# A change to a kernel

A Trainium2 kernel in raw Bass. Each change is traced through the code before it is run; then its result is given, and at the end why.

## The inputs

From the reference program:

~~~python
D_MODEL = 2048
BATCH = 1
SEQ = 256
DEPTH = 2
MEM_LEN = 256
DN_HEADS = 8
DN_HEAD_DIM = 128
DN_WIDTH = DN_HEADS * DN_HEAD_DIM
DN_CONV = 4
DN_CHUNK = 64
CV_WIDTH = D_MODEL // 2
CV_KERNEL = 31
SB_HEADS = 16
SB_HEAD_DIM = D_MODEL // SB_HEADS
SB_WIDTH = SB_HEADS * SB_HEAD_DIM
SB_BLOCK = 128
MEM_HEADS = 4
MEM_HEAD_DIM = D_MODEL // 8
MEM_WIDTH = MEM_HEADS * MEM_HEAD_DIM
N_EVEN = (DEPTH + 1) // 2
N_ODD = DEPTH // 2
EVEN_IN = 3 * DN_WIDTH + DN_WIDTH + 2 * DN_HEADS + 2 * CV_WIDTH + CV_WIDTH + 2 * MEM_WIDTH
EVEN_MIX = DN_WIDTH + CV_WIDTH + MEM_WIDTH
ODD_IN = 3 * SB_WIDTH + SB_WIDTH + 2 * MEM_WIDTH
ODD_MIX = SB_WIDTH + MEM_WIDTH
EPS = 1e-6
kernel_name = "hybrid_deltanet_conformer_stickbreak_memory"
_drawn_inputs = setup_inputs
def setup_inputs(seed: int = 0) -> dict:
    key = jax.random.key(seed)
    ks = jax.random.split(key, 24)
    f32 = jnp.float32
    nrm = lambda k, shape, scale: jax.random.normal(k, shape, f32) * scale
    gain = lambda k, shape: 1.0 + 0.05 * jax.random.normal(k, shape, f32)
    dt = jnp.exp(jax.random.uniform(ks[9], (N_EVEN, DN_HEADS), f32,
                                    math.log(1e-3), math.log(1e-1)))
    return {
        "x": nrm(ks[0], (BATCH, SEQ, D_MODEL), 1.0),
        "mem": nrm(ks[1], (BATCH, MEM_LEN, D_MODEL), 1.0),
        "mem_norm_g": gain(ks[2], (D_MODEL,)),
        "w_mem_kv": nrm(ks[3], (D_MODEL, 2 * MEM_WIDTH), D_MODEL ** -0.5),
        "mem_k_norm_g": gain(ks[4], (MEM_HEAD_DIM,)),
        "ev_norm_g": gain(ks[5], (N_EVEN, D_MODEL)),
        "ev_w_in": nrm(ks[6], (N_EVEN, D_MODEL, EVEN_IN), D_MODEL ** -0.5),
        "ev_conv_qkv": nrm(ks[7], (N_EVEN, DN_CONV, 3 * DN_WIDTH), DN_CONV ** -0.5),
        "ev_a_log": jnp.log(jax.random.uniform(ks[8], (N_EVEN, DN_HEADS), f32, 1.0, 16.0)),
        "ev_dt_bias": dt + jnp.log(-jnp.expm1(-dt)),
        "ev_dn_norm_g": gain(ks[10], (N_EVEN, DN_HEAD_DIM)),
        "ev_dw_w": nrm(ks[11], (N_EVEN, CV_KERNEL, CV_WIDTH), CV_KERNEL ** -0.5),
        "ev_dw_b": nrm(ks[12], (N_EVEN, CV_WIDTH), 0.02),
        "ev_ln_g": gain(ks[13], (N_EVEN, CV_WIDTH)),
        "ev_ln_b": nrm(ks[14], (N_EVEN, CV_WIDTH), 0.02),
        "ev_q_norm_m": gain(ks[15], (N_EVEN, MEM_HEAD_DIM)),
        "ev_w_out": nrm(ks[16], (N_EVEN, EVEN_MIX, D_MODEL), EVEN_MIX ** -0.5),
        "od_norm_g": gain(ks[17], (N_ODD, D_MODEL)),
        "od_w_in": nrm(ks[18], (N_ODD, D_MODEL, ODD_IN), D_MODEL ** -0.5),
        "od_q_norm_c": gain(ks[19], (N_ODD, SB_HEAD_DIM)),
        "od_k_norm_c": gain(ks[20], (N_ODD, SB_HEAD_DIM)),
        "od_q_norm_m": gain(ks[21], (N_ODD, MEM_HEAD_DIM)),
        "od_w_out": nrm(ks[22], (N_ODD, ODD_MIX, D_MODEL), ODD_MIX ** -0.5),
    }
def setup_inputs(seed=0):
    import zlib
    import numpy as np
    out = dict(_drawn_inputs(seed))
    spreads = {}
    factors = {'mem_norm_g': 8.0,
     'mem_k_norm_g': 8.0,
     'ev_dn_norm_g': 2.912,
     'ev_dw_b': 6.547,
     'ev_ln_g': 4.456,
     'ev_ln_b': 8.0,
     'ev_q_norm_m': 8.0,
     'od_q_norm_c': 25.932,
     'od_k_norm_c': 24.667,
     'od_q_norm_m': 8.0}
    for name, (base, spread) in spreads.items():
        noise = np.random.default_rng([zlib.crc32(name.encode()), seed]).standard_normal(out[name].shape)
        drawn = base * np.exp(spread * noise) if base else spread * noise
        out[name] = __import__('jax').numpy.asarray(drawn.astype(out[name].dtype))
    for name, factor in factors.items():
        out[name] = (out[name] * factor).astype(out[name].dtype)
    return out
~~~

## The kernel

This version passes the check below. Parts that the changes do not touch are left out, as marked.

~~~python
import math
import concourse.bass as bass
from concourse import mybir
from contextlib import ExitStack
F32 = mybir.dt.float32
F32R = mybir.dt.float32r
BF16 = mybir.dt.bfloat16
ALU = mybir.AluOpType
ACT = mybir.ActivationFunctionType
AX = mybir.AxisListType
D = 2048
S = 256
T = 2
KT = D // 128
DNW, CVW, MW, SBW = 1024, 1024, 1024, 2048
H_DN, H_MEM, H_SB = 8, 4, 16
# ... lines 17 to 19 left out
Q0, K0, V0, ZA0, BA0 = 0, DNW, 2 * DNW, 3 * DNW, 4 * DNW
GA0 = BA0 + 2 * H_DN
# ... lines 22 to 25 left out
JOBS = []
def _jobs():
    for g in range(2):
        for base in (Q0, K0, V0, GA0, GB0, ZA0):
            JOBS.append(("ev_in", 0, base + 512 * g, KT, 0))
    for c0 in (ZB0, ZB0 + 512, QM0, QM0 + 512, ZM0, ZM0 + 512):
        JOBS.append(("ev_in", 0, c0, KT, 0))
# ... lines 33 to 47 left out
F_OA, F_MEM, F_OB, F_OM, F_H, F_ODD = 16, 24, 40, 48, 56, 72
_jobs()
J_ZB, J_QM, J_ZM, J_OA, J_MEM, J_OB, J_OM, J_ODIN, J_ODOUT = 12, 14, 16, 18, 22, 26, 30, 34, 54
ADDED = [j for j in range(len(JOBS)) if JOBS[j][0] in ("ev_out", "od_out")]
COPIED = [j for j in range(len(JOBS)) if j not in ADDED]
CH0 = []
_n = 0
for _j in JOBS:
    CH0.append(_n)
    _n += _j[3] // 2
CH0.append(_n)
NCH = _n
JOB_OF = [j for j in range(len(JOBS)) for _ in range(JOBS[j][3] // 2)]
LOW, HIGH = list(range(8)), list(range(8, 16))
SLOT = 6 * (LOW + HIGH)
def fills_of(j):
    return range(JOBS[j][4], JOBS[j][4] + JOBS[j][3])
LAST_CHUNK = {}
for _j in range(len(JOBS)):
    for _i, _f in enumerate(fills_of(_j)):
        LAST_CHUNK[_f] = CH0[_j] + _i // 2 + 1
def chunks_before_fill(n):
    before = [m for m in range(n) if SLOT[m] == SLOT[n]]
    return LAST_CHUNK[before[-1]] if before else 0
VEC = [("ev_norm_g", 16), ("mem_norm_g", 16), ("od_norm_g", 16), ("mem_k_norm_g", 2), ("ev_q_norm_m", 2),
       ("od_q_norm_m", 2), ("ev_dn_norm_g", 1), ("od_q_norm_c", 1), ("od_k_norm_c", 1), ("ev_dw_b", 8),
       ("ev_ln_g", 8), ("ev_ln_b", 8)]
VCOL = {}
_n = 0
for _name, _c in VEC:
    VCOL[_name] = _n
    _n += _c
NVEC = _n
V_CONV = 128
# ... lines 82 to 88 stand in the diff
PSLOT.update({J_MEM: 0, J_MEM + 1: 1})
PSLOT.update({j: (j - J_ODIN) % 4 for j in range(J_ODIN, J_ODOUT)})
J_Q, J_K, J_V, J_GLU, J_ZA = (0, 6), (1, 7), (2, 8), (3, 9), (5, 11)
def make_plan(last_job):
    placed = []
    def stream(k, pos, items):
        for step, cost in items:
            if step == "at":
                pos = max(pos, cost)
                continue
            if step == "wait":
                pos += cost
                continue
            placed.append((int(pos), k, len(placed), step))
            pos += cost
        return pos
    def after(j):
        return CH0[j + 1] + 3
    def deltanet(g):
        h0 = 4 * g
        s = []
        for h in range(h0, h0 + 4):
            s += [(("dnT", h), .2), (("dnC", h), 1.2), (("dnS", h), .9), (("dnU", h), DN_STEP - 2.1)]
            s += [(("dnB", h - 1), .1)] if h > h0 else []
        s += [("wait", 1), (("dnB", h0 + 3), 1), (("dnV", g), 2), (("dnR", g), 2.2)]
        s += [(("dnG", h), 1) for h in range(h0, h0 + 4)]
        a, b = 2 * g, 2 * g + 1
        s += [("wait", .5), (("d4x", 7 * a), 1)]
        for l in range(7):
            s += [(("d4y", 7 * a + l), 0), (("d4x", 7 * b + l), 1 if l else 1.6)]
            s += [(("d4y", 7 * b + l), 0 if l < 6 else 1)] + ([(("d4x", 7 * a + l + 1), 1)] if l < 6 else [])
        for n in range(11):
            now = [("d5" + "abcde"[n - 2 * q], h0 + q) for q in range(4) if 0 <= n - 2 * q < 5]
            s += [(st, 0) for st in now[:-1]] + [(now[-1], 1)]
# ... lines 123 to 133 stand in the diff
    p = stream(1, after(J_V[0]), work)
    stream(1, p, last)
    work, last = deltanet(1)
    start = max(int(p) + 2, after(J_V[1]))
    p = stream(1, start, work)
    for g in range(2):
        stream(1, after(J_ZA[g]) - 1, [(("za", g), 0)])
    inverted = p - 11
    stream(3, p, [(("mload", b), 1.5) for b in range(4)])
    oa = stream(1, p, last)
    stream(3, oa, [(("xload", b), 1.5) for b in range(4)])
    conv = [(("glu", 0), 1)] + [(("gT", ct), 1) for ct in range(4)]
    conv += [(("conv", q), CONV_STEP[0]) for q in range(26)] + [("at", start + 15)]
    conv += [(("conv", q), CONV_STEP[1]) for q in range(26, 32)]
    conv += [("at", after(J_GLU[1] + 1)), (("glu", 1), 1)] + [(("gT", ct), 1) for ct in range(4, 8)]
    conv += [(("conv", q), CONV_STEP[2]) for q in range(32, 64)]
    p = stream(2, after(J_GLU[0] + 1), conv)
    stream(3, max(after(J_ZB + 1), int(inverted) + 1), [(("zT", n), 1) for n in range(8)])
    p = stream(2, p, [(("lnm", 0), 2)])
    p = int(p) + 1
    stream(2, p, [(("lnv", ct), 0) for ct in range(8)])
    p = stream(2, p, [(("lnr", 0), 4)])
    q = stream(3, max(after(J_ZM), oa, p), [(("zT", n), 1) for n in range(8, 12)])
    q = stream(3, max(after(J_ZM + 1), q), [(("zT", n), 1) for n in range(12, 16)])
    p = stream(2, q, [(("lno", ct), .8) for ct in range(8)])
    stream(4, oa + 1, [(("mqs", i), 1) for i in range(2)])
    p = stream(4, after(J_MEM) + 1, [(("mks", 0), 4.5)] + [(("mkT", dt), .5) for dt in range(4)])
    p = stream(4, after(J_MEM + 1), [(("mks", 1), 2.5)] + [(("mkT", dt), .5) for dt in range(4, 8)])
    p = stream(4, p, [(("mqT", dt), .5) for dt in range(8)])
# ... lines 163 to 208 left out
    if last_job < len(JOBS):
        stop = plan.index(("evac", last_job - 1)) + 1
        plan = [q for q in plan[:stop] if not (q[0] in ("chunk", "split") and q[1] >= CH0[last_job])
                and not (q[0] == "xt" and q[1] >= F_H)]
    return plan
def prog(nc, x, mem, vecs, w, a_log, dt_bias, out, last_job=len(JOBS)):
    plan = make_plan(last_job)
    jobs = JOBS[:last_job]
    nch = CH0[last_job]
    ctx = ExitStack()
    with ctx:
        def sb(name, shape, dt=F32):
            return ctx.enter_context(nc.sbuf_tensor(name, shape, dt))
        def sem(name):
            return ctx.enter_context(nc.semaphore(name))
        raw = sb("raw", [128, RAWS, 2, 512])
        whi = sb("whi", [128, RING, 2, 512], F32R)
        wlo = sb("wlo", [128, RING, 2, 512], F32R)
        xhi = sb("xhi", [128, 16, S], F32R)
        xlo = sb("xlo", [128, 16, S], F32R)
        hid = sb("hid", [128, T, D])
# ... lines 230 to 234 left out
        ident = sb("ident", [128, 128])
# ... lines 236 to 246 left out
        alog = sb("alog", [128, H_DN])
        dtb = sb("dtb", [128, H_DN])
# ... lines 249 to 272 left out
        flat = hid[:, :, :].rearrange("p t d -> p (t d)")
        pflat = proj[:, :, :, :].rearrange("p a t n -> p (a t n)")
        cflat = cvr[:, :, :].rearrange("p a s -> p (a s)")
        mflat = mix[:, :, :].rearrange("p a s -> p (a s)")
        ykqv = reg[:, 0:3072].rearrange("p (h c s) -> p h c s", h=4, c=3)
        ofx = reg[:, 3072:4096].rearrange("p (a m n) -> p a m n", a=2, m=4)
        tok = flat[:, 0:1536].rearrange("p (h c n) -> p h c n", h=4, c=3)
        aq = flat[:, 1536:3584].rearrange("p (m c n) -> p m c n", m=8, c=2)
        dw = [v.rearrange("p (c n) -> p c n", c=4) for v in (flat[:, 3584:4096], scr[:, 512:1024])]
        tinv = mflat[:, 12 * S:16 * S].rearrange("p (a m n) -> p a m n", a=2, m=4)
        tinvt = mflat[:, 4 * S:8 * S].rearrange("p (a m n) -> p a m n", a=2, m=4)
        za = mflat[:, 16 * S:24 * S].rearrange("p (t n) -> p t n", t=T)
        level = mflat[:, 8 * S:8 * S + 896].rearrange("p (l n) -> p l n", l=7)
        memx = reg[:, :].rearrange("p (t d) -> p t d", t=T)
        kmt = reg[:, 0:2048].rearrange("p (a s) -> p a s", a=8)
        vm = reg[:, 2048:4096].rearrange("p (t n) -> p t n", t=T)
        qmt = [v[:, 0:2048].rearrange("p (a s) -> p a s", a=8) for v in (pflat, cflat)]
        prob = scr[:, 0:512].rearrange("p (t m) -> p t m", t=T)
        probt = scr[:, 512:1024].rearrange("p (m s) -> p m s", m=2)
        qk = cflat[:, 0:2048].rearrange("p (a c s) -> p a c s", a=4, c=2)
        wts = cflat[:, 2048:2432]
        absz = scr[:, 0:384]
        spz = scr[:, 512:896]
        beyond, valid = mflat[:, 21 * S:21 * S + 384], mflat[:, 21 * S + 384:24 * S]
        vrow = pflat[:, 0:512].rearrange("p (a n) -> p a n", a=4)
        wba = reg[:, 0:256].rearrange("p (k n) -> p k n", k=16)
        bar = reg[0:2 * H_DN, 256:512]
        bah = whi[:, RING - 1, 0, 0:256].rearrange("p (k n) -> p k n", k=16)
        bal = wlo[:, RING - 1, 0, 0:256].rearrange("p (k n) -> p k n", k=16)
        def psum(name):
            return ctx.enter_context(nc.psum_tensor(name, [128, 512], F32))
        pj = [[psum(f"job{a}{t}") for t in range(T)] for a in range(2)]
        M = [psum(f"mixer{i}") for i in range(4)]
# ... lines 306 to 312 stand in the diff
        s_out = sem("output_stored")
        s_hi = sem("chunk_high_parts")
        s_lo = sem("chunk_remainders")
        s_pe = sem("chunks_multiplied")
        s_evA = sem("job_results_copied")
        s_evD = sem("job_results_added")
        s_xp = sem("rows_transposed")
        s_xh = sem("fill_high_parts")
        s_xl = sem("fill_remainders")
        s_const = sem("constants_made")
        s_vp = sem("vectors_transposed")
        s_vt = sem("vectors_copied")
        s_ss = sem("row_squares_summed")
        s_ms = sem("row_mean_squares")
        s_rstd = sem("row_rstd")
        s_wbh = sem("ba_weights_high")
        s_wbl = sem("ba_weights_low")
        s_bap = sem("ba_multiplied")
        s_bac = sem("ba_rows_copied")
        s_batp = sem("ba_transposed")
        s_ba = sem("ba_copied")
        s_baA = sem("ba_scalar_steps")
        s_baD = sem("ba_vector_steps")
        s_gcp = sem("decays_summed")
        s_gc = sem("decays_copied")
        s_zat = sem("za_tanh")
        s_za = sem("za_gates")
        s_dnT = sem("dn_qkv_transposed")
        s_tap = sem("dn_last_tap")
        s_cv4 = sem("dn_other_taps")
# ... lines 343 to 459 left out
        def read(step, i):
            par = (i // 7) % 2
            return {"first": (s_vt, 1), "vec": (s_vt, 2), "xt": (s_xl, i + 1), "ba": (s_bac, 1), "bat": (s_ba, 1), "bas": (s_gc, 1),
# ... lines 463 to 518 left out
            return n - F_OA if n < F_MEM else n - F_OB + 8 if n < F_H else n - F_ODD
        def mix_ready(n):
            kt, odd = mix_tile(n), n >= F_H
            if odd and kt < 16:
                return s_sbo, kt + 1
            if kt < 8:
                return s_mixa, kt + 1
            if kt < 16:
                return s_mixb, kt - 7
            return s_mao, 8 * odd + kt - 15
        def halves(m, par, l):
            return m[:, par, :, :].rearrange("p m n -> p (m n)").rearrange("p (b c r) -> p b c r", c=2, r=1 << l)
        def dn_source(c):
            return (M[0][:, S:2 * S], M[0][:, 0:S], M[1][:, 0:S])[c]
        def dn_tile(h, c):
            return (8 + h, h, 16 + h)[c]
        mm = nc.tensor.matmul
        act = nc.scalar.activation
        vec = nc.vector
        MQJOB = [J_QM, J_QM + 1, J_ODIN + 16, J_ODIN + 17, J_MEM, J_MEM + 1]
        MQSLOT = [2, 3, 0, 1, 0, 1]
        order = {0: 1, 1: 2, 4: 3, 5: 4, 2: 5, 3: 6}
        block = ctx.enter_context(nc.Block())
        @block.sync
        def _(sp):
            def load_chunk(c):
                j = JOB_OF[c]
                name, r0, c0, _, _ = JOBS[j]
                r = r0 + 256 * (c - CH0[j])
                if c >= RAWS:
# ... lines 549 to 567 stand in the diff
                j = last_job - 4 + b
                sp.wait_ge(*evac_done(j))
                sp.dma_start(out[:, 512 * b:512 * b + 512].rearrange("(t p) d -> p t d", p=128),
                             hid[:, :, 512 * b:512 * b + 512]).then_inc(s_out, 16)
                stores += 16
            sp.wait_ge(s_out, stores)
        @block.gpsimd
        def _(gp):
            own = [0]
            def link(ins):
                own[0] += 1
                ins.then_inc(s_poolq, 1)
                gp.wait_ge(s_poolq, own[0])
            def keep(t, pattern, base, mult, op, fill):
                link(nc.gpsimd.affine_select(out=t, in_=t, compare_op=op, fill=fill, base=base,
                                             pattern=pattern, channel_multiplier=mult))
            link(nc.gpsimd.memset(ident[:, :], 0.0))
            nc.gpsimd.affine_select(out=ident[:, :], in_=ident[:, :], compare_op=ALU.not_equal, fill=1.0, base=0,
                                    pattern=[[-1, 128]], channel_multiplier=1).then_inc(s_const, 1)
            for t, v in ((identb, 0.0), (ones, 1.0), (upto, 1.0), (mhalf, -0.5)):
                link(nc.gpsimd.memset(t[:, :], v))
            link(nc.gpsimd.memset(shut[:, :, :], 0.0))
            link(nc.gpsimd.memset(level, 0.0))
            keep(identb[:, :], [[-1, 128]], 0, 1, ALU.not_equal, 1.0)
            keep(upto[:, :], [[1, 128]], 0, -1, ALU.is_ge, 0.0)
            keep(shut[:, 0, :], [[1, 128]], 0, -1, ALU.is_gt, NEG)
            keep(shut[:, 1, :], [[1, 128]], 0, -1, ALU.is_ge, NEG)
            for l in range(7):
                h = 1 << l
                nb = 64 // h
# ... lines 598 to 605 left out
            def do_rstd(src):
                gp.wait_ge(s_ms, src + 1)
                power(rstd[:, src, :], ssq[:, src, :], T, s_rstd)
# ... lines 609 to 640 left out
            def do_sbk(_):
                gp.wait_ge(s_xl, F_H)
# ... lines 643 to 662 left out
        def _(sc):
# ... lines 664 to 668 left out
            def split(c):
                sc.wait_ge(s_raw[c % RAWS], 16 * (c // RAWS + 1))
                if c >= RING:
                    sc.wait_ge(s_pe, c - RING + 1)
                if c == 2 * RING - 1:
                    sc.wait_ge(s_bap, 1)
                act(whi[:, c % RING, :, :], raw[:, c % RAWS, :, :], ACT.Copy).then_inc(s_hi, 1)
            def do_vec(_):
# ... lines 677 to 682 left out
                act(qgain[:, :], gain("od_q_norm_c", 0), ACT.Copy, scale=128.0 ** -0.5)
            def do_evac(j):
                if j in ADDED:
                    return
                src = 0 if j < J_OA else 1 if j < J_OB else 2
                sc.wait_ge(s_rstd, src + 1)
                sc.wait_ge(s_pe, CH0[j + 1])
                if j in PSLOT:
                    for q in slot_jobs(j):
                        sc.wait_ge(*q)
                else:
                    sc.wait_ge(s_ss, 2)
                for t in range(T):
                    if j in PSLOT:
                        dst = proj[:, PSLOT[j], t, :]
                    else:
                        dst = vm[:, t, 512 * (j - J_MEM - 2):512 * (j - J_MEM - 2) + 512]
                    ins = act(dst, pj[j % 2][t][:, :], ACT.Copy, scale=rstd[:, src, t:t + 1])
                ins.then_inc(evac_done(j)[0], 1)
            def fill_wait(n):
                if chunks_before_fill(n):
                    sc.wait_ge(s_pe, chunks_before_fill(n))
            def do_xt(n):
                sc.wait_ge(s_xp, turned(n))
                fill_wait(n)
                act(xhi[:, SLOT[n], :], M[banks("xt", n)[0]][:, 0:S], ACT.Copy, scale=xt_gain(n)).then_inc(s_xh, 1)
            def do_mf(n):
                sc.wait_ge(*mix_ready(n))
                fill_wait(n)
# ... lines 712 to 718 stand in the diff
                    sc.wait_ge(s_zp, 16)
                else:
                    sc.wait_ge(*evac_done(J_ODIN - 1))
                    sc.wait_ge(s_scp, 4)
                o = 0 if src == 1 else 2048
                link(act(pflat[:, 0:2048], (memx if src == 1 else hid)[:, 0, :], ACT.Square, accum_out=ssq[:, src, 0:1]))
                ins = act(pflat[:, o:o + 2048], (memx if src == 1 else hid)[:, 1, :], ACT.Square, accum_out=ssq[:, src, 1:2])
                ins.then_inc(s_ss, 1)
            def do_baw(_):
                sc.wait_ge(s_small, 48)
                sc.wait_ge(s_pe, RING)
                act(bah, wba, ACT.Copy).then_inc(s_wbh, 1)
            def do_ba(_):
                sc.wait_ge(s_bap, 1)
                act(bar, M[0][0:16, 0:S], ACT.Copy).then_inc(s_bac, 1)
            def do_bat(_):
                sc.wait_ge(s_batp, 1)
                sc.wait_ge(s_rstd, 1)
                for t in range(T):
                    ins = act(ba[:, t, :], M[1][:, 16 * t:16 * t + 16], ACT.Copy, scale=rstd[:, 0, t:t + 1])
                ins.then_inc(s_ba, 1)
                sc.wait_ge(s_ba, 1)
                act(beta[:, :, :], ba[:, :, 0:H_DN], ACT.Tanh, scale=0.5).then_inc(s_baA, 1)
                link(act(alog[:, :], alog[:, :], ACT.Exp))
                sc.wait_ge(s_baD, 1)
                link(act(ge[:, :, :], gu[:, :, :], ACT.Abs))
                link(act(ge[:, :, :], ge[:, :, :], ACT.Exp, scale=-1.0))
                sc.wait_ge(s_baD, 2)
                act(ge[:, :, :], ge[:, :, :], ACT.Ln, bias=1.0)
                act(lnb[:, :, :], beta[:, :, :], ACT.Ln).then_inc(s_baA, 1)
# ... lines 749 to 824 left out
            def do_lnm(_):
# ... lines 826 to 833 left out
            def do_lnr(_):
# ... lines 835 to 841 left out
            def do_zT(n):
# ... lines 843 to 849 left out
                elif n == 16:
                    sc.wait_ge(s_xl, F_OM)
                elif n == 32:
                    sc.wait_ge(s_xl, F_H)
# ... lines 854 to 904 left out
            def do_tab(_):
# ... lines 906 to 910 left out
                else:
                    sc.wait_ge(s_mixb, 8)
                act(qk[:, h % 4, 0, :], M[0][:, 0:S], ACT.Copy, scale=qgain[:, 0:1])
                act(qk[:, h % 4, 1, :], M[0][:, S:2 * S], ACT.Copy, scale=gain("od_k_norm_c", 0)).then_inc(s_sbT, 1)
            def do_sbz(h):
                sc.wait_ge(s_sbzp, h + 1)
                sc.wait_ge(s_sbr, 2 * (h // 4) + 2)
                if h:
                    sc.wait_ge(s_sbar, h)
                link(act(absz, M[1][:, 0:384], ACT.Abs))
                link(act(absz, absz, ACT.Exp, scale=-1.0))
                act(absz, absz, ACT.Ln, bias=1.0).then_inc(s_sbA, 1)
            def do_sbe(h):
                sc.wait_ge(s_sbar, h + 1)
                act(spz, spz, ACT.Exp).then_inc(s_sbE, 1)
            def do_mload(b):
                sc.wait_ge(s_5cp, 8)
                sc.wait_ge(s_5dp, 8)
                sc.dma_start(memx[:, :, 512 * b:512 * b + 512],
                             mem[:, 512 * b:512 * b + 512].rearrange("(t p) d -> p t d", p=128)).then_inc(s_min, 16)
            def do_xload(b):
                sc.wait_ge(s_mixa, 8)
                sc.dma_start(hid[:, :, 512 * b:512 * b + 512],
                             x[:, 512 * b:512 * b + 512].rearrange("(t p) d -> p t d", p=128)).then_inc(s_xre, 16)
            steps = {"split": split, "evac": do_evac, "xt": do_xt, "mf": do_mf, "rstd": do_rstd,
                     "baw": do_baw, "ba": do_ba, "bat": do_bat,
                     "za": do_za, "dnC": do_dnC, "dnS": do_dnS, "dnB": do_dnB, "dnV": do_dnV, "dnG": do_dnG, "d4x": do_d4x,
                     "d5a": do_d5a, "d5b": do_d5b, "d5c": do_d5c, "d5d": do_d5d, "d5e": do_d5e, "d7": do_d7,
                     "glu": do_glu, "gT": do_gT, "lnm": do_lnm, "lnv": do_lnv, "lnr": do_lnr, "lno": do_lno,
# ... lines 940 to 945 stand in the diff
            for st, i in plan:
                if st in steps:
                    steps[st](i)
        @block.vector
        def _(ve):
            own = [0]
            def link(ins):
                own[0] += 1
                ins.then_inc(s_dveq, 1)
                ve.wait_ge(s_dveq, own[0])
            def split(c):
                ve.wait_ge(s_hi, c + 1)
                vec.tensor_tensor(wlo[:, c % RING, :, :], raw[:, c % RAWS, :, :], whi[:, c % RING, :, :].bitcast(F32),
                                  ALU.subtract).then_inc(s_lo, 1)
            def do_evac(j):
                if j in COPIED:
                    return
                b = JOBS[j][2] // 512
                ve.wait_ge(s_pe, CH0[j + 1])
                ve.wait_ge(s_xre, 64)
                if evac_done(j)[1] > 1:
                    ve.wait_ge(s_evD, evac_done(j)[1] - 1)
                if j == J_ODOUT:
                    ve.wait_ge(s_xp, turned(F_H + KT - 1))
                    ve.wait_ge(s_ss, 3)
                for t in range(T):
                    v = hid[:, t, 512 * b:512 * b + 512]
                    ins = vec.tensor_tensor(v, v, pj[j % 2][t][:, :], ALU.add)
                ins.then_inc(s_evD, 1)
            def do_xt(n):
                ve.wait_ge(s_xh, n + 1)
                vec.scalar_tensor_tensor(out=xlo[:, SLOT[n], :], in0=M[banks("xt", n)[0]][:, 0:S], scalar=xt_gain(n),
                                         in1=xhi[:, SLOT[n], :].bitcast(F32), op0=ALU.mult, op1=ALU.subtract
                                         ).then_inc(s_xl, 1)
            def do_mf(n):
                ve.wait_ge(s_xh, n + 1)
                vec.tensor_tensor(xlo[:, SLOT[n], :], mix[:, mix_tile(n), :],
                                  xhi[:, SLOT[n], :].bitcast(F32), ALU.subtract).then_inc(s_xl, 1)
            def do_rstd(src):
                ve.wait_ge(s_ss, src + 1)
                vec.tensor_scalar(ssq[:, src, :], ssq[:, src, :], 1.0 / D, EPS, ALU.mult, ALU.add).then_inc(s_ms, 1)
            def do_baw(_):
                ve.wait_ge(s_wbh, 1)
                vec.tensor_tensor(bal, wba, bah.bitcast(F32), ALU.subtract).then_inc(s_wbl, 1)
            def do_bat(_):
                ve.wait_ge(s_ba, 1)
                ve.wait_ge(s_small, 48)
                vec.tensor_tensor(gu[:, :, :], ba[:, :, H_DN:2 * H_DN],
                                  dtb[:, :].unsqueeze(1).broadcast_to([128, T, H_DN]), ALU.add).then_inc(s_baD, 1)
# ... lines 995 to 1001 left out
                vec.scalar_tensor_tensor(out=gl_in[:, :, :], in0=ge[:, :, :], scalar=-1.0,
                                         in1=alog[:, :].unsqueeze(1).broadcast_to([128, T, H_DN]),
                                         op0=ALU.mult, op1=ALU.mult).then_inc(s_baD, 1)
            def do_bas(_):
# ... lines 1006 to 1064 left out
            def do_d4x(i):
                pr, l = divmod(i, 7)
                g, par = divmod(pr, 2)
                if l == 0:
                    ve.wait_ge(s_x1p[par], 7 * g + 1)
                    eye = ident[:, :].unsqueeze(1).broadcast_to([128, 4, 128])
# ... lines 1071 to 1133 left out
            def do_lnm(_):
# ... lines 1135 to 1137 left out
            def do_lnr(_):
# ... lines 1139 to 1214 left out
            def do_sbc(h):
                ve.wait_ge(s_sbcp, h + 1)
                if h:
                    ve.wait_ge(s_sbop, h)
                vec.tensor_tensor(wts, M[1][:, 0:384], valid[:, :], ALU.mult).then_inc(s_sbW, 1)
            def do_sbo(h):
                ve.wait_ge(s_sbop, h + 1)
                ve.wait_ge(s_z, 16 + h + 1)
                v = mix[:, h, :]
                vec.scalar_tensor_tensor(out=v, in0=M[2][:, 0:S], scalar=0.5, in1=v, op0=ALU.mult, op1=ALU.mult
                                         ).then_inc(s_sbo, 1)
            steps = {"split": split, "evac": do_evac, "xt": do_xt, "mf": do_mf, "rstd": do_rstd,
                     "baw": do_baw, "bat": do_bat, "bas": do_bas,
                     "za": do_za, "dnC": do_dnC,
                     "dnU": do_dnU, "dnB": do_dnB, "dnV": do_dnV, "dnR": do_dnR, "dnG": do_dnG, "d4x": do_d4x,
                     "d4y": do_d4y, "d5c": do_d5c, "d5e": do_d5e, "d6": do_d6, "gate": do_gate, "glu": do_glu,
                     "conv": do_conv, "lnm": do_lnm, "lnr": do_lnr, "lno": do_lno, "zT": do_zT, "mqs": do_mqs,
                     "mks": do_mks, "mas": do_mas, "mao": do_mao, "sbn": do_sbn, "sbz": do_sbz, "sbc": do_sbc, "sbo": do_sbo}
            ve.wait_ge(s_vt, 1)
            for st, i in plan:
                if st in steps:
                    steps[st](i)
        @block.tensor
        def _(pe):
            def take(st, i):
                for q in bank_free[st, i]:
                    pe.wait_ge(*q)
            def three(out_, k, t, hi, lo, first, last):
                xh, xl = xhi[:, k, 128 * t:128 * t + 128], xlo[:, k, 128 * t:128 * t + 128]
# ... lines 1244 to 1255 stand in the diff
                for k in (2 * i, 2 * i + 1):
                    for t in range(T):
                        ins = three(pj[j % 2][t][:, :], SLOT[fill + k], t, whi[:, c % RING, k % 2, :],
                                    wlo[:, c % RING, k % 2, :], k == 0, k == kts - 1)
                ins.then_inc(s_pe, 1)
            def turn(dst, src):
                return nc.tensor.transpose(dst, src, ident[:, :])
# ... lines 1263 to 1269 stand in the diff
                else:
                    src, k = hid, n - F_H
                    pe.wait_ge(*evac_done(J_OM + k // 4))
                take("xt", n)
                for t in range(T):
                    ins = turn(M[banks("xt", n)[0]][:, 128 * t:128 * t + 128], src[:, t, 128 * k:128 * k + 128])
                ins.then_inc(s_xp, 1)
            def do_vec(_):
                pe.wait_ge(s_vrow, 16 * 14)
                take("vec", 0)
                for a, n in enumerate((NVEC, 96, 128, 120)):
                    ins = nc.tensor.transpose(M[0][:, 128 * a:128 * a + n], vrow[0:n, a, :], ident[0:n, 0:n])
                ins.then_inc(s_vp, 1)
            def do_ba(_):
                pe.wait_ge(s_wbl, 1)
                pe.wait_ge(s_xl, 16)
                take("ba", 0)
                for k in range(KT):
                    for a, b in ((bah, xhi), (bal, xhi), (bah, xlo)):
                        ins = mm(M[0][0:16, 0:S], a[:, k, :], b[:, k, :], start=(k == 0 and a is bah and b is xhi),
                                 stop=(k == KT - 1 and b is xlo))
                ins.then_inc(s_bap, 1)
            def do_bat(_):
                pe.wait_ge(s_bac, 1)
                take("bat", 0)
                for t in range(T):
                    ins = nc.tensor.transpose(M[1][:, 16 * t:16 * t + 16], bar[:, 128 * t:128 * t + 128], ident[0:16, 0:16])
                ins.then_inc(s_batp, 1)
            def do_bas(_):
# ... lines 1299 to 1302 left out
                mm(M[2][:, 0:16], upto[:, :], g, start=True, stop=True)
                mm(M[2][:, 16:32], ones[:, :], g, start=True, stop=True).then_inc(s_gcp, 1)
            def do_dnT(h):
# ... lines 1306 to 1308 left out
                for c, slot in enumerate((PSLOT[J_Q[g]], PSLOT[J_K[g]], PSLOT[J_V[g]])):
# ... lines 1310 to 1313 left out
            def do_dnB(h):
# ... lines 1315 to 1317 left out
                for a in range(4):
                    ins = mm(M[2][:, 384 + a:385 + a], scr[:, 128 * a:128 * a + 128], ones[:, 0:1], start=True, stop=True)
# ... lines 1320 to 1328 left out
            def do_dnG(h):
# ... lines 1330 to 1332 left out
                for t in range(T):
                    tc = slice(128 * t, 128 * t + 128)
                    mm(M[0][:, 256 * t:256 * t + 256].rearrange("p (c n) -> p c n", c=2), ykqv[:, hl, 0, tc],
                       ykqv[:, hl, 0:2, tc], start=True, stop=True)
                for t in range(T):
                    mm(M[1][:, 256 * t:256 * t + 256], identb[:, :], shut[:, :, :].rearrange("p c n -> p (c n)"),
                       start=(t == 0), stop=False, skip_group_check=True)
                    for c in range(2):
                        o = 256 * t + 128 * c
                        r = 16 * c + 2 * hl + t
                        ins = mm(M[1][:, o:o + 128], ident[0:24, r:r + 1].broadcast_to([24, 128]), rows[:, g, :],
                                 start=False, stop=True, skip_group_check=True)
                ins.then_inc(s_gp, 1)
            def do_d4x(i):
# ... lines 1347 to 1352 left out
                for m in range(4):
                    ins = mm(M[0][:, 128 * m:128 * m + 128], ofx[:, par, m, :], tinv[:, par, m, :] if l else ident[:, :],
                             start=True, stop=True)
                ins.then_inc(s_x1p[par], 1)
            def do_d4y(i):
# ... lines 1358 to 1363 left out
                for m in range(4):
                    m1, m2 = (M[b][:, 64 * m:64 * m + 64].rearrange("p (b r) -> p b r", r=1 << l) for b in (1, 2))
                    x0, t1 = (v[:, par, m, :].rearrange("p (b c r) -> p b c r", c=2, r=1 << l) for v in (ofx, tinvt))
                    if l < 6:
                        mm(m1, tinvt[:, par, m, :], x0[:, :, 0, :], start=True, stop=True)
                    ins = mm(m2, ofx[:, par, m, :], t1[:, :, 1, :], start=True, stop=True)
# ... lines 1370 to 1372 left out
            def do_d5a(h):
# ... lines 1374 to 1376 left out
                mm(M[0][:, 0:128], inverse(h, 0), tok[:, h % 4, 1, :], start=True, stop=True).then_inc(s_5ap, 1)
            def do_d5b(h):
                pe.wait_ge(s_5a, h + 1)
                take("d5b", h)
                mm(M[1][:, 0:128], tok[:, h % 4, 0, :], dw[h % 2][:, 0, :], start=True, stop=True)
                mm(M[1][:, 128:256], aq[:, 2 * (h % 4), 1, :], dw[h % 2][:, 0, :], start=True, stop=True).then_inc(s_5bp, 1)
            def do_d5c(h):
                pe.wait_ge(s_5b, h + 1)
                take("d5c", h)
                mm(M[2][:, 0:128], ykqv[:, h % 4, 0, 128:256], dw[h % 2][:, 1, :], start=True, stop=True)
                mm(M[2][:, 128:256], ykqv[:, h % 4, 1, 128:256], dw[h % 2][:, 1, :], start=True, stop=True).then_inc(s_5cp, 1)
            def do_d5d(h):
                pe.wait_ge(s_5c, h + 1)
                take("d5d", h)
                mm(M[0][:, 0:128], inverse(h, 1), tok[:, h % 4, 2, :], start=True, stop=True).then_inc(s_5dp, 1)
            def do_d5e(h):
                pe.wait_ge(s_5d, h + 1)
                take("d5e", h)
                mm(M[1][:, 0:128], aq[:, 2 * (h % 4) + 1, 1, :], dw[h % 2][:, 2, :], start=True, stop=True).then_inc(s_5ep, 1)
# ... lines 1396 to 1408 left out
            def do_lnm(_):
                pe.wait_ge(s_cv, 8 * TAPS)
                take("lnm", 0)
                for ct in range(8):
                    ins = mm(M[3][:, 0:S], ones[:, :], cvr[:, ct, :], start=(ct == 0), stop=(ct == 7))
                ins.then_inc(s_mup, 1)
            def do_lnv(ct):
                pe.wait_ge(s_lsq, ct + 1)
                take("lnv", ct)
                mm(M[3][:, 0:S], ones[:, :], cvr[:, 8 + ct % 2, :], start=(ct == 0), stop=(ct == 7)).then_inc(s_lvp, 1)
            def do_zT(n):
                j, slot, col, _ = zsource(n)
# ... lines 1421 to 1441 left out
            def do_mas(n):
# ... lines 1443 to 1446 left out
                for t in range(T):
                    for dt in range(2):
                        ins = mm(M[0][:, 256 * t:256 * t + 256], qmt[n // 4][:, 2 * hd + dt, 128 * t:128 * t + 128],
# ... lines 1450 to 1458 left out
            def do_mao(m):
# ... lines 1460 to 1464 left out
                for mt in range(2):
                    o = 256 * hd + 128 * dt
                    ins = mm(M[banks("mao", m)[0]][:, 0:S], vm[:, mt, o:o + 128], probt[:, mt, :],
# ... lines 1468 to 1473 left out
                    for t in range(T):
                        o = 256 * c + 128 * t
                        ins = turn(M[0][:, o:o + 128], proj[:, c, t, 128 * (h % 4):128 * (h % 4) + 128])
                ins.then_inc(s_sbtp, 1)
            def do_sbz(h):
                pe.wait_ge(s_sbT, h + 1)
                take("sbz", h)
                q, k = qk[:, h % 4, 0, :], qk[:, h % 4, 1, :]
                mm(M[1][:, 0:128], q[:, 0:128], k[:, 0:128], start=True, stop=True)
                mm(M[1][:, 128:384], q[:, 128:S], k[:, 0:S], start=True, stop=True).then_inc(s_sbzp, 1)
            def do_sbc(h):
                pe.wait_ge(s_sbE, h + 1)
                for a in range(3):
                    ins = turn(M[1][:, 128 * a:128 * a + 128], spz[:, 128 * a:128 * a + 128])
                ins.then_inc(s_sbcp, 1)
            def do_sbo(h):
                pe.wait_ge(s_sbW, h + 1)
                pe.wait_ge(*evac_done(J_ODIN + 4 * (h // 4) + 2))
                take("sbo", h)
                v = proj[:, 2, :, 128 * (h % 4):128 * (h % 4) + 128]
                mm(M[2][:, 0:S], v[:, 0, :], wts[:, 0:256], start=True, stop=False, skip_group_check=True)
                mm(M[2][:, 128:S], v[:, 1, :], wts[:, 256:384], start=False, stop=True, skip_group_check=True
                   ).then_inc(s_sbop, 1)
            steps = {"chunk": do_chunk, "xt": do_xt, "vec": do_vec, "ba": do_ba, "bat": do_bat, "bas": do_bas,
                     "dnT": do_dnT, "dnB": do_dnB, "dnR": do_dnR,
                     "dnG": do_dnG, "d4x": do_d4x, "d4y": do_d4y, "d5a": do_d5a, "d5b": do_d5b, "d5c": do_d5c,
                     "d5d": do_d5d, "d5e": do_d5e, "d7": do_d7, "gT": do_gT, "lnm": do_lnm, "lnv": do_lnv,
                     "zT": do_zT, "mqT": do_mqT, "mkT": do_mkT, "mas": do_mas, "mat": do_mat, "mao": do_mao,
                     "sbT": do_sbT, "sbz": do_sbz, "sbc": do_sbc, "sbo": do_sbo}
# ... lines 1503 to 1508 stand in the diff
INS = ["x", "mem", "mem_norm_g", "w_mem_kv", "mem_k_norm_g", "ev_norm_g", "ev_w_in", "ev_conv_qkv", "ev_a_log",
       "ev_dt_bias", "ev_dn_norm_g", "ev_dw_w", "ev_dw_b", "ev_ln_g", "ev_ln_b", "ev_q_norm_m", "ev_w_out",
       "od_norm_g", "od_w_in", "od_q_norm_c", "od_k_norm_c", "od_q_norm_m", "od_w_out"]
LAST = len(JOBS)
def kernel(**inputs):
    import numpy as np
    import concourse.bacc as bacc
    from concourse.bass_utils import run_bass_kernel_spmd
    nc = bacc.Bacc("TRN2", target_bir_lowering=False, num_devices=1)
    arrays, d = {}, {}
    for name in INS:
        a = np.ascontiguousarray(inputs[name])
        arrays[f"in_{name}_dram"] = a
        d[name] = nc.dram_tensor(f"in_{name}_dram", a.shape, mybir.dt.from_np(a.dtype), kind="ExternalInput").ap()
    out = nc.dram_tensor("out_dram", (1, S, D), F32, kind="ExternalOutput").ap()
    def vecs(vrow):
        rows = []
        for name, n in VEC:
            v = d[name]
            v = v[0, :] if len(v.shape) == 2 else v
            rows.append((vrow[VCOL[name]:VCOL[name] + n, 0, :], v.rearrange("(k p) -> k p", p=128)))
        rows.append((vrow[0:96, 1, :], d["ev_conv_qkv"][0, :, :].rearrange("k (c p) -> (k c) p", p=128)))
        dw = d["ev_dw_w"][0, :, :].rearrange("k (c p) -> (k c) p", p=128)
        return rows + [(vrow[0:128, 2, :], dw[0:128, :]), (vrow[0:120, 3, :], dw[128:248, :])]
    w = {"ev_in": d["ev_w_in"][0, :, :], "mem": d["w_mem_kv"], "ev_out": d["ev_w_out"][0, :, :],
         "od_in": d["od_w_in"][0, :, :], "od_out": d["od_w_out"][0, :, :]}
    prog(nc, d["x"][0, :, :], d["mem"][0, :, :], vecs, w, d["ev_a_log"][0, :], d["ev_dt_bias"][0, :],
         out[0, :, :], LAST)
    r = run_bass_kernel_spmd(nc, [arrays], core_ids=[0])
    return r.results[0]["out_dram"]
~~~

## The check

Each version is built for the chip and then run in the instruction-level simulator with its race detector on. The run must end, and the outputs must be finite and agree with the reference within bounds. A version can fail by a data race, a semaphore race, a deadlock, NaN or inf, wrong values, a read of memory that it has not written, or a refusal by the build. The simulator fills memory that was never written with NaN and refuses most reads of bytes that still belong to an earlier tile.

## Change 1, to the kernel above

~~~diff
--- before.py
+++ after.py
@@ -82,7 +82,8 @@
 V_DW = 256
 NV = 512
 RAWS, RING, AHEAD = 6, 7, 4
-FIRST = 4
+X_PIECES = ((0, 256), (256, 512), (512, 1024), (1024, 1536), (1536, 2048))
+WARM = 6
 DN_STEP = 3.5
 CONV_STEP = (1.15, 1.0, 1.35)
 PSLOT = dict(zip(range(J_OA), (0, 1, 2, 3, 0, 1, 2, 3, 0, 1, 2, 3, 0, 1, 2, 3, 0, 1)))
@@ -123,11 +124,11 @@
         last = [(("d6", g), 1)] + [(("gate", h), .25) for h in range(h0, h0 + 4)]
         return s, last + [("wait", 1)] + [(("d7", h), 2 - 1.2 * g) for h in range(h0, h0 + 4)]
     for c in range(NCH):
-        stream(7 if c < 16 else 0, max(-1, c - min(AHEAD, 2 + c // 4)), [(("split", c), 0)])
+        stream(-2 if c == 0 else 7 if c < 16 else 0, max(-1, c - min(AHEAD, 2 + c // 4)), [(("split", c), 0)])
     stream(0, -1, [(("xt", n), 0) for n in range(2)])
     for n in range(2, KT):
         stream(0, n // 2 - 2, [(("xt", n), 0)])
-    stream(0, 4, [(("vec", 0), 0)])
+    stream(0, 6, [(("vec", 0), 0)])
     stream(0, 6, [(("rstd", 0), 0)])
     stream(0, RING + 1, [(("baw", 0), 1), (("ba", 0), 2), (("bat", 0), 4), (("bas", 0), 0)])
     work, last = deltanet(0)
@@ -306,7 +307,7 @@
         s_gain = sem("x_gain_loaded")
         s_vrow = sem("vector_rows_loaded")
         s_small = sem("small_inputs_loaded")
-        s_xin = [sem(f"x_columns_loaded{b}") for b in range(4)]
+        s_xin = [sem(f"x_columns_loaded{b}") for b in range(len(X_PIECES))]
         s_min = sem("mem_loaded")
         s_xre = sem("x_loaded_again")
         s_raw = [sem(f"raw_chunk_loaded{i}") for i in range(RAWS)]
@@ -549,19 +550,7 @@
                     sp.wait_ge(s_lo, c - RAWS + 1)
                 sp.dma_start(raw[:, c % RAWS, :, :], w[name][r:r + 256, c0:c0 + 512].rearrange("(k p) n -> p k n", p=128)
                              ).then_inc(s_raw[c % RAWS], 16)
-            sources = vecs(vrow)
-            sp.dma_start(sources[0][0], sources[0][1]).then_inc(s_gain, 16)
-            for b in range(FIRST):
-                sp.dma_start(hid[:, :, 512 * b:512 * b + 512],
-                             x[:, 512 * b:512 * b + 512].rearrange("(t p) d -> p t d", p=128)).then_inc(s_xin[b], 16)
-                load_chunk(b)
-            for dst, src in sources[1:]:
-                sp.dma_start(dst, src).then_inc(s_vrow, 16)
-            sp.dma_start(wba, w["ev_in"][:, BA0:BA0 + 16].rearrange("(k p) n -> p k n", p=128),
-                         allow_slow_non_contiguous=True).then_inc(s_small, 16)
-            sp.dma_start(alog[:, :], a_log.partition_broadcast(128)).then_inc(s_small, 16)
-            sp.dma_start(dtb[:, :], dt_bias.partition_broadcast(128)).then_inc(s_small, 16)
-            for c in range(FIRST, nch):
+            for c in range(nch):
                 load_chunk(c)
             stores = 0
             for b in range(4):
@@ -712,7 +701,7 @@
                 act(xhi[:, SLOT[n], :], mix[:, mix_tile(n), :], ACT.Copy).then_inc(s_xh, 1)
             def do_rstd(src):
                 if src == 0:
-                    for b in range(4):
+                    for b in range(len(X_PIECES)):
                         sc.wait_ge(s_xin[b], 16)
                 elif src == 1:
                     sc.wait_ge(s_min, 64)
@@ -940,6 +929,16 @@
                      "zT": do_zT, "mqs": squares, "mks": lambda i: squares(4 + i), "mqT": do_mqT, "mkT": do_mkT,
                      "mas": do_mas, "mat": do_mat, "sbn": do_sbn, "tab": do_tab, "sbT": do_sbT, "sbz": do_sbz,
                      "sbe": do_sbe, "mload": do_mload, "xload": do_xload, "vec": do_vec}
+            sources = vecs(vrow)
+            sc.dma_start(sources[0][0], sources[0][1]).then_inc(s_gain, 16)
+            for b, (c0, c1) in enumerate(X_PIECES):
+                sc.dma_start(hid[:, :, c0:c1], x[:, c0:c1].rearrange("(t p) d -> p t d", p=128)).then_inc(s_xin[b], 16)
+            for dst, src in sources[1:]:
+                sc.dma_start(dst, src).then_inc(s_vrow, 16)
+            sc.dma_start(wba, w["ev_in"][:, BA0:BA0 + 16].rearrange("(k p) n -> p k n", p=128),
+                         allow_slow_non_contiguous=True).then_inc(s_small, 16)
+            sc.dma_start(alog[:, :], a_log.partition_broadcast(128)).then_inc(s_small, 16)
+            sc.dma_start(dtb[:, :], dt_bias.partition_broadcast(128)).then_inc(s_small, 16)
             sc.wait_ge(s_vp, 1)
             act(vt[:, 0:16], M[0][:, 0:16], ACT.Copy).then_inc(s_vt, 1)
             sc.wait_ge(s_vt, 1)
@@ -1244,12 +1243,30 @@
                 mm(out_, xh, hi, start=first, stop=False)
                 mm(out_, xh, lo, start=False, stop=False)
                 return mm(out_, xl, hi, start=False, stop=last)
+            def first_chunk():
+                pe.wait_ge(s_hi, 1)
+                for k in range(2):
+                    pe.wait_ge(s_xh, k + 1)
+                    for t in range(T):
+                        mm(pj[0][t][:, :], xhi[:, SLOT[k], 128 * t:128 * t + 128], whi[:, 0, k, :], start=(k == 0), stop=False)
+                pe.wait_ge(s_lo, 1)
+                for k in range(2):
+                    for t in range(T):
+                        mm(pj[0][t][:, :], xhi[:, SLOT[k], 128 * t:128 * t + 128], wlo[:, 0, k, :], start=False, stop=False)
+                pe.wait_ge(s_xl, 2)
+                for k in range(2):
+                    for t in range(T):
+                        ins = mm(pj[0][t][:, :], xlo[:, SLOT[k], 128 * t:128 * t + 128], whi[:, 0, k, :], start=False, stop=False)
+                ins.then_inc(s_pe, 1)
             def do_chunk(c):
                 j = JOB_OF[c]
                 kts, fill = JOBS[j][3], JOBS[j][4]
                 i = c - CH0[j]
                 if i == 0 and j >= 2:
                     pe.wait_ge(*evac_done(j - 2))
+                if c == 0:
+                    first_chunk()
+                    return
                 if all(JOBS[q][4] != fill for q in range(j)):
                     pe.wait_ge(s_xl, fill + 2 * i + 2)
                 pe.wait_ge(s_lo, c + 1)
@@ -1263,7 +1280,7 @@
             def do_xt(n):
                 if n < F_OA:
                     src, k = hid, n
-                    pe.wait_ge(s_xin[k // 4], 16)
+                    pe.wait_ge(s_xin[k // 2 if k < 4 else k // 4 + 1], 16)
                 elif n < F_OB:
                     src, k = memx, n - F_MEM
                     pe.wait_ge(s_min, 64)
@@ -1503,6 +1520,8 @@
             pe.wait_ge(s_const, 1)
             pe.wait_ge(s_gain, 16)
             nc.tensor.transpose(M[0][:, 0:16], vrow[0:16, 0, :], ident[0:16, 0:16]).then_inc(s_vp, 1)
+            for _ in range(WARM):
+                mm(M[3][:, 0:128], ident[:, :], ident[:, :], start=True, stop=True)
             for st, i in plan:
                 if st in steps:
                     steps[st](i)
~~~

### Trace

1. The hunks in order.
 - Constants: `FIRST` goes; `X_PIECES` (five column ranges) and `WARM = 6` arrive.
 - Plan: `("split", 0)` gets key -2 instead of 7; `("vec", 0)` moves from position 4 to 6.
 - Semaphores: `s_xin` grows from four to five.
 - Sync: the x, vector-row, `wba`, `alog` and `dtb` loads leave; the loop is `for c in range(nch)`.
 - Scalar `do_rstd`: waits for five `s_xin`. Scalar prologue: the removed loads appear as `sc.dma_start`, x in five pieces.
 - Tensor: `first_chunk()` handles chunk 0 over `pj[0][0]`, `pj[0][1]`; `do_xt` has a new `s_xin` index; six matmuls write `M[3][:, 0:128]`.

2. Constants. The pieces 0:256, 256:512, 512:1024, 1024:1536, 1536:2048 tile 2048 columns without gap or overlap. The printed uses of `FIRST` were both in the removed block. Whether a left-out line names it cannot be seen.

3. Does the new `xt` index name the piece that holds its columns? Fill k reads `hid` columns 128k to 128k+127. k = 0, 1 gives 0; k = 2, 3 gives 1; k = 4..7 gives 2; k = 8..11 gives 3; k = 12..15 gives 4. At k = 15 columns 1920:2048 lie in piece 4. Each semaphore has one DMA of 16, and the wait is for 16, so no partial count of another transfer can meet it. The Trainium skill's DMA page says that only the full 16 means all data landed. This closes.

4. Counts of the moved loads. `vecs` returns 12 vector rows, one conv row and two depthwise rows, 15 in all. `sources[0]` raises `s_gain` to 16; the other 14 raise `s_vrow` to 224, and `do_vec` waits for `16 * 14` = 224. `s_small` gets 3 × 16 = 48, which `do_baw` and vector `do_bat` wait for. All these waits are for the final total, so mixed completions cannot satisfy them early.

5. Are the moved loads legal on their new queue, and can they block it? They are plain same-dtype DMAs; the scalar queue already issues `mload` and `xload`. They precede `sc.wait_ge(s_vp, 1)` in program order. The tensor queue waits for `s_const` (pool) and `s_gain` (first of these loads), transposes, and raises `s_vp` to 1. No cycle arises. Destinations: `hid`, `vrow`, `reg[:, 0:256]`, `alog`, `dtb`, all before any compute on the scalar queue; none is written by the sync chunk loads, which go to `raw`. `vecs`, `vrow`, `wba` and `w` come from the enclosing function.

6. Does sync still load chunks safely? Chunks 0..5 fill six `raw` slots; from c = 6 the guarded branch includes `sp.wait_ge(s_lo, c - RAWS + 1)`, so chunk 6 waits for the remainder of chunk 0. The guard condition depends on c only. Loads 0..5 are now independent of x, and x is independent of them.

7. Plan order of split 0. Its position is max(-1, 0 - min(4, 2)) = -1, key -2; `xt` 0..3 sit at -1 with key 0; split 1 is at -1 with key 7. So scalar and vector run split 0 first, provided the left-out sort is on these tuples, as their form suggests. Scalar split 0 waits only for `s_raw[0]` = 16, which sync supplies unconditionally. Vector split 0 waits for `s_hi` = 1. Neither needs anything from an `xt`, so moving it forward cannot close a cycle.

8. Does the later `vec` collide with `rstd`? `vrow` is `pflat[:, 0:512]`. `do_rstd(0)` writes `pflat[:, 0:2048]` by the `ACT.Square` line, and its printed waits are only `s_xin`. The order must therefore come from `vec`. Both now have position 6 and key 0; the third tuple entry is `len(placed)`, and `stream(0, 6, [(("vec", 0), 0)])` is called before the `rstd` stream. So `vec` stays first on the scalar queue. The start of scalar `do_vec` is left out, but it copies what the four transposes produced in M[0] and cannot be correct without a wait on their `s_vp` increment; `s_vp` is attached to the last transpose, and matmuls complete in program order by the Trainium skill's TensorE page. The diff leaves that body alone. The ordering survives.

9. Is anything in need of `vec` between positions 4 and 6? `xt` 14 and 15 (position 5) now precede it. Their gain is that of `ev_norm_g`, columns 0..15, and the prologue copies `vt[:, 0:16]` under `s_vt` = 1. Vector also waits for `s_vt` 1. `baw` starts at 8 and `ba` at 9, and evacuation of job 0 needs chunk 7. The bank waits in `bank_free` are taken per step with `read` giving `(s_vt, 2)` for `vec` and `(s_xl, i + 1)` for `xt`; the code building it is left out, though steps are keyed to the plan. No printed consumer comes early.

10. `first_chunk` data. `s_hi` ≥ 1 covers `whi` slot 0. For k = 0, `s_xh` ≥ 1; for k = 1, `s_xh` ≥ 2; scalar alone raises `s_xh`, one per fill, in the plan's fill order. `s_lo` ≥ 1 covers `wlo` slot 0; `s_xl` ≥ 2 covers `xlo` slots 0 and 1. Every operand has its writer waited for.

11. `first_chunk` sums. Per bank `pj[0][t]`: xhi·whi for k = 0 (`start=True`) and k = 1, then xhi·wlo for both, then xlo·whi for both: six products, the same six as two calls of `three`. Could a start clear the other t's sum? By the Trainium skill's PSUM page a start clears bits in its own 2 KiB bank only, and the two t are two [128, 512] F32 tensors of one bank each. Chunk 1 continues with k = 2, so `first` is false and it adds; k = 15 closes the group. `s_pe` rises once, on the last of twelve matmuls, so all later counts hold.

12. Can the early return lose a wait? The skipped ones are `s_xl` ≥ 0 + 0 + 2 = 2 and `s_lo` ≥ 1; both are inside. Job 0 has no evacuation wait. Does chunk 0 deadlock? It needs `xt` 0, 1 and split 0 from scalar and vector, exactly the set that the old `s_xl` ≥ 2 and `s_lo` ≥ 1 implied.

13. Warm matmuls. Operands are `ident` F32 [128, 128], as in `d4x` at l = 0; `s_const` ≥ 1 was waited for just above. `M[3]` at that moment has no other user, since the plan loop follows on the same queue. Might a later user of M[3] race? Its tensor write follows in issue order, and matmuls complete in program order; any scalar or vector reader waits for that later write's increment, so it also follows the warm writes. Each later group begins with a start or a transpose, as in `lnm` with `start=(ct == 0)`, so the identity values do not leak into sums. No row tiling is involved.

14. Weighing. No fault stands. The riskiest new access is the `ACT.Square` write over `vrow` now that `vec` shares position 6 with `rstd`; the call order of the two `stream(0, 6, ...)` lines closes it. Next is `first_chunk`, closed by its four waits. What remains is the left-out bank assignment, which must follow the moved `vec`. The forecast is a pass.

Verdict before the run: it passes the check (chance of passing: 87 in 100).

### Result

The version passed the check. It also gave the right result on a Trainium2 chip.

## Why change 1 passed

A near version failed with a semaphore race:

~~~text
SemaphoreRace: PE (I-6681) waits for semaphore $103 x_columns_loaded0 >= 16, which can be met by Activation (I-1180) (incremented it to 16) and also by Activation (I-1181) (incremented it to 32): on hardware the wait may pass after either.
~~~

From that version to this one:

~~~diff
--- before.py
+++ after.py
@@ -308,5 +308,5 @@
         s_vrow = sem("vector_rows_loaded")
         s_small = sem("small_inputs_loaded")
-        s_xin = [sem(f"x_columns_loaded{b}") for b in range(4)]
+        s_xin = [sem(f"x_columns_loaded{b}") for b in range(len(X_PIECES))]
         s_min = sem("mem_loaded")
         s_xre = sem("x_loaded_again")
@@ -702,6 +702,6 @@
             def do_rstd(src):
                 if src == 0:
-                    for b in range(4):
-                        sc.wait_ge(s_xin[b], 32 if b == 0 else 16)
+                    for b in range(len(X_PIECES)):
+                        sc.wait_ge(s_xin[b], 16)
                 elif src == 1:
                     sc.wait_ge(s_min, 64)
@@ -932,7 +932,6 @@
             sources = vecs(vrow)
             sc.dma_start(sources[0][0], sources[0][1]).then_inc(s_gain, 16)
-            for c0, c1 in X_PIECES:
-                sc.dma_start(hid[:, :, c0:c1], x[:, c0:c1].rearrange("(t p) d -> p t d", p=128)
-                             ).then_inc(s_xin[c0 // 512], 16)
+            for b, (c0, c1) in enumerate(X_PIECES):
+                sc.dma_start(hid[:, :, c0:c1], x[:, c0:c1].rearrange("(t p) d -> p t d", p=128)).then_inc(s_xin[b], 16)
             for dst, src in sources[1:]:
                 sc.dma_start(dst, src).then_inc(s_vrow, 16)
@@ -1282,5 +1281,5 @@
                 if n < F_OA:
                     src, k = hid, n
-                    pe.wait_ge(s_xin[k // 4], 32 if k in (2, 3) else 16)
+                    pe.wait_ge(s_xin[k // 2 if k < 4 else k // 4 + 1], 16)
                 elif n < F_OB:
                     src, k = memx, n - F_MEM
~~~

The place most easily broken is the split of the first x load into two DMAs of 256 columns. The near version kept four semaphores and sent both pieces to `s_xin[c0 // 512]`: 0 // 512 and 256 // 512 are both 0. Its `xt` steps 0 and 1 waited for 16 there while the full total was 32. The message names that wait, `x_columns_loaded0 >= 16`, as one that either Activation DMA can meet; which `xt` step PE (I-6681) belongs to is not printed. By the message's rule such a wait may pass after either increment.

The DMA page gives the hardware side: a transfer's 16 comes from engines that finish independently, and two DMAs in flight on one semaphore can fill a count before the first has landed.

In the passing version `.then_inc(s_xin[b], 16)` under `enumerate(X_PIECES)` gives each of the five pieces its own semaphore with one increment of 16, so 16 is the final value. `s_xin[k // 2 if k < 4 else k // 4 + 1]` selects the piece holding columns 128k to 128k+127: 0, 0, 1, 1, then 2, 3 and 4 for four fills each. `do_rstd` waits for all five before squaring whole rows.

`first_chunk` holds by its waits on `s_hi`, `s_xh`, `s_lo` and `s_xl`.

The trace in hindsight. The forecast was right. Step 3 decided it: one DMA of 16 per semaphore, and the mapping of k to pieces recounts correctly. Step 14, however, ranks the `ACT.Square` write over `vrow` as riskiest, while the near version's failure lay in the semaphore sharing that step 3 closed.
Step 7 rested on the left-out sort of the plan, step 8 on the left-out start of scalar `do_vec`, step 9 on the left-out `bank_free`; step 2 left open an unseen use of `FIRST`. The pass settles that the build met no missing name and that the checker found no race or deadlock there; the chip result was also right.

To carry over. When one DMA is split into pieces, check that each wait on a partial total has its own semaphore, or that the increments it does not count are ordered after the wait or after the increments it counts: two DMAs adding 16 to one semaphore with neither order make a wait for 16 ambiguous.
